# A change to a kernel

A Trainium2 kernel in Tile. Each change is traced through the code before it is run; then its result is given, and at the end why.

## The inputs

From the reference program:

~~~python
D_MODEL = 1024
BATCH = 1
SEQ = 1024
DEPTH = 1
CTX_LEN = 256
GRID_W = 64
RET_HEADS = 4
RET_DK = 128
RET_DV = 128
RET_QK = RET_HEADS * RET_DK
RET_V = RET_HEADS * RET_DV
DIFF_HEADS = 4
DIFF_HD = 64
DIFF_DV = 2 * DIFF_HD
DIFF_QK = DIFF_HEADS * 2 * DIFF_HD
DIFF_V = DIFF_HEADS * DIFF_DV
MIX_WIDTH = RET_V + DIFF_V
IN_COLS = 2 * RET_QK + 2 * RET_V + 2 * DIFF_QK + DIFF_V
D_FF = 2816
CONV_WIDTH = 3
CHUNK = 128
Q_BLOCK = 128
ROPE_BASE = 10000.0
EPS = 1e-6
GN_EPS = 1e-5
N_MOD = 6
kernel_name = "hybrid_retention_diffattn_dit_layer"
_drawn_inputs = setup_inputs
def setup_inputs(seed: int = 0) -> dict:
    key = jax.random.key(seed)
    ks = jax.random.split(key, 20)
    f32 = jnp.float32
    D = D_MODEL
    a = 5.0 + jnp.arange(RET_HEADS, dtype=f32)
    base_logit = jnp.log(2.0 ** a - 1.0)
    return {
        "x": jax.random.normal(ks[0], (BATCH, SEQ, D), f32),
        "c": jax.random.normal(ks[1], (BATCH, D), f32),
        "ctx": jax.random.normal(ks[2], (BATCH, CTX_LEN, D), f32),
        "c_ctx": jax.random.normal(ks[3], (D,), f32),
        "w_mod": jax.random.normal(ks[4], (DEPTH, D, N_MOD * D), f32) * (0.5 * D ** -0.5),
        "b_mod": jax.random.normal(ks[5], (DEPTH, N_MOD * D), f32) * 0.02,
        "norm1_g": 1.0 + 0.02 * jax.random.normal(ks[6], (DEPTH, D), f32),
        "w_in": jax.random.normal(ks[7], (DEPTH, D, IN_COLS), f32) * D ** -0.5,
        "ret_decay_logit": base_logit[None, None, :] + 0.1 * jax.random.normal(ks[8], (DEPTH, 2, RET_HEADS), f32),
        "ret_gn_g": 1.0 + 0.02 * jax.random.normal(ks[9], (DEPTH, 2, RET_V), f32),
        "diff_lambda": 0.1 * jax.random.normal(ks[10], (DEPTH, 4, DIFF_HD), f32),
        "diff_subln_g": 1.0 + 0.02 * jax.random.normal(ks[11], (DEPTH, DIFF_V), f32),
        "w_out": jax.random.normal(ks[12], (DEPTH, MIX_WIDTH, D), f32) * MIX_WIDTH ** -0.5,
        "norm2_g": 1.0 + 0.02 * jax.random.normal(ks[13], (DEPTH, D), f32),
        "w_up": jax.random.normal(ks[14], (DEPTH, D, 2 * D_FF), f32) * D ** -0.5,
        "conv_w": jax.random.normal(ks[15], (DEPTH, CONV_WIDTH, 2 * D_FF), f32) * CONV_WIDTH ** -0.5,
        "conv_b": 0.02 * jax.random.normal(ks[16], (DEPTH, 2 * D_FF), f32),
        "w_down": jax.random.normal(ks[17], (DEPTH, D_FF, D), f32) * D_FF ** -0.5,
        "final_g": 1.0 + 0.02 * jax.random.normal(ks[18], (D,), f32),
    }
def setup_inputs(seed=0):
    import zlib
    import numpy as np
    out = dict(_drawn_inputs(seed))
    spreads = {}
    factors = {'norm1_g': 6.214,
     'ret_gn_g': 8.0,
     'diff_lambda': 5.072,
     'diff_subln_g': 8.0,
     'norm2_g': 8.0,
     'conv_b': 8.0,
     'final_g': 2.903}
    for name, (base, spread) in spreads.items():
        noise = np.random.default_rng([zlib.crc32(name.encode()), seed]).standard_normal(out[name].shape)
        drawn = base * np.exp(spread * noise) if base else spread * noise
        out[name] = __import__('jax').numpy.asarray(drawn.astype(out[name].dtype))
    for name, factor in factors.items():
        out[name] = (out[name] * factor).astype(out[name].dtype)
    return out
~~~

## The kernel

This version passes the check below. Parts that the changes do not touch are left out, as marked.

~~~python
import itertools
from contextlib import ExitStack, nullcontext
import concourse.bass as bass
import concourse.tile as tile
from concourse import mybir
from concourse._compat import with_exitstack
F32 = mybir.dt.float32
F32R = mybir.dt.float32r
BF16 = mybir.dt.bfloat16
AF = mybir.ActivationFunctionType
ALU = mybir.AluOpType
AX = mybir.AxisListType
PSUM = bass.MemoryType.PSUM
DRAM = bass.MemoryType.DRAM
P = 128
D = 1024
KD = D // P
L = 1024
NT = L // P
LC = 256
NTC = LC // P
LK = LC + L
NKT = LK // P
H = 4
DFF = 2816
NF = DFF // P
EPS = 1e-6
GN_EPS = 1e-5
LAMBDA_INIT = 0.2
RET_SCALE = 128.0 ** -0.5
DIFF_SCALE = 64.0 ** -0.5
COL_C = 0
COL_BMOD = 16
COL_N1 = 64
COL_N2 = 72
COL_SUB = 80
COL_CW = 84
COL_CB = COL_CW + 132
NCOLS = COL_CB + 44
SQP = float(P) ** 0.5
K_ID = 0
K_REL = K_ID + P
K_Q = K_REL + 2 * H * P
K_M = K_Q + 2 * H * P
K_K = K_M + 2 * P
NCONST = K_K + 2 * H
R_BMOD = 0
R_GN = 6144
R_FG = R_GN + 1024
R_DEC = R_FG + 1024
R_LAM = R_DEC + 8
TAIL = 3
EARLY = ("S1", "M1", "S0", "M0", "E1", "E0", "R", "C")
# ... lines 54 to 59 stand in the diff
@with_exitstack
def kernel_body(
    ctx: ExitStack,
    tc: tile.TileContext,
    x: bass.AP,
    ctxt: bass.AP,
    cols: bass.AP,
    rows: bass.AP,
    consts: bass.AP,
    rope: bass.AP,
    w_mod: bass.AP,
    w_mod2: bass.AP,
    w_in: bass.AP,
    w_out: bass.AP,
    w_up: bass.AP,
    w_down: bass.AP,
    out: bass.AP,
):
    nc = tc.nc
    mm = nc.tensor.matmul
    kp = ctx.enter_context(tc.tile_pool(name="kp", bufs=1))
    edge = ctx.enter_context(tc.tile_pool(name="edge", bufs=1, side="right"))
    dr = ctx.enter_context(tc.tile_pool(name="dr", bufs=1, space=DRAM))
    cl = kp.tile([P, NCOLS], F32, name="cl")
    nc.sync.dma_start(out=cl, in_=cols)
    def pad(pool, n):
        nc.vector.memset(pool.tile([P, n // 4], F32, name="pad", bufs=1), 0.0)
    pad(kp, 96)
    pad(edge, 224)
    ident = kp.tile([P, P], F32, name="ident")
    mhalf = kp.tile([P, 32], F32, name="mhalf")
    nc.vector.memset(mhalf, -0.5)
    ones = kp.tile([P, P], F32, name="ones")
    nc.vector.memset(ones, 1.0)
    def rsqrt(out_ap, in_ap, mul, eps, n):
        nc.vector.tensor_scalar(out=out_ap, in0=in_ap, scalar1=mul, scalar2=eps, op0=ALU.mult, op1=ALU.add)
        nc.gpsimd.tensor_tensor(out=out_ap, in0=out_ap, in1=mhalf[:, :n], op=ALU.pow)
    def order_only(ins, before):
        tc.add_manual_dep(ins, before.name, mybir.DependencyInfo(mybir.DependencyClass.NoSync, mybir.DependencyReason.DATA), reason="order")
    def in_order(start):
        last = {}
        for ins in nc.cur_bb.bb.instructions[start:]:
            if ins.engine not in FORCE:
                continue
            if ins.engine in last:
                order_only(ins, last[ins.engine])
            last[ins.engine] = ins
    def passes(ps, lt, rt, first, last, more=False):
        lh, ll = lt
        rh, rl = rt
        mm(ps, lh, rh, start=first, stop=False, skip_group_check=more)
        mm(ps, lh, rl, start=False, stop=False, skip_group_check=more)
        return mm(ps, ll, rh, start=False, stop=last, skip_group_check=more)
    rk_d = [dr.tile([P, L], F32, name=f"rk{h}") for h in range(H)]
    kvg_d = [dr.tile([P, H, 3, 2, P], F32, name=f"kvg{g}") for g in range(NKT // 2)]
    g1_d = dr.tile([P, D], F32, name="g1d")
    g2_d = dr.tile([P, D], F32, name="g2d")
    dq_d = [dr.tile([64, 2, 2, L], F32, name=f"dq{h}") for h in range(H)]
    dk_d = [dr.tile([64, 2, 2, LK], F32, name=f"dk{h}") for h in range(H)]
    dv_d = dr.tile([LK, 512], F32, name="dvd")
    x1_d = [dr.tile([P, D], F32, name=f"x1d{t}") for t in range(NT)]
    M = NF // 2
    a_d = [[dr.tile([P, 2, 512], F32, name=f"ad{i}_{m}") for m in range(M)] for i in range(3)]
    a_d.append([dr.tile([P, 2, 512], F32, name=f"ad3_{m}") for m in range((M + 1) // 2)])
    yr_d = [dr.tile([P, 2, H, 512], F32, name=f"yrd{i}") for i in range(2)]
    m2 = kp.tile([P, 2, KD], F32, name="m2")
    nlam = kp.tile([P, 1], F32, name="nlam")
    subg = kp.tile([P, H], F32, name="subg")
    aload = ctx.enter_context(ExitStack())
    with ExitStack() as p1:
        pctx = p1.enter_context(ExitStack())
        first = ExitStack()
        xr = first.enter_context(tc.tile_pool(name="xr", bufs=1, side="right"))
        hp = p1.enter_context(tc.tile_pool(name="hp", bufs=1))
        psx = p1.enter_context(ExitStack())
        pst = psx.enter_context(tc.tile_pool(name="pst1", bufs=3, space=PSUM, side="right"))
        psl = p1.enter_context(ExitStack())
        ps_a = psl.enter_context(tc.tile_pool(name="psa1", bufs=2, space=PSUM))
        psbS = psx.enter_context(ExitStack())
        ps_b = psbS.enter_context(tc.tile_pool(name="psb1", bufs=3, space=PSUM))
# ... lines 140 to 160 left out
        def stream_parts(b):
# ... lines 162 to 165 left out
            def get(k, c0, c1):
                return tuple(t[:, k % 2, c0:c1] for t in sl[k // 2])
            return get, more
        def stream_block(b):
            get, more = stream_parts(b)
            for _ in range(KD // 2):
                more()
            return get
# ... lines 174 to 193 left out
        class Pair:
# ... lines 195 to 233 left out
            def turn(self, behind=None):
                pt = tr_tile([P, 2, P], "pyt")
                for s in range(2):
                    ins = nc.tensor.transpose(pt[:, s, :], self.y[:, s, :], ident)
                    if behind is not None:
                        order_only(ins.ins, behind.ins)
# ... lines 240 to 244 left out
        states_at, last_y, turned_q, newest, newest_reads = {}, [], {}, [], []
        def states(heads):
# ... lines 247 to 263 left out
            for i, (h, d, g, cs) in enumerate(seq):
                if i % len(one) == 0:
                    states_at[h] = [rt.tile([P, NT, P], F32, name=f"S{e}") for e in range(2)]
                    last, made = [None, None], [-2, -2]
# ... lines 268 to 274 left out
                for c in cs:
                    made[d] += 1
                    k = made[d] if made[d] >= 0 else NT - 1
# ... lines 278 to 354 left out
        def rotated(pt, dst, rtab, blk, scale, col0, h, hf, eng=nc.vector):
# ... lines 356 to 365 left out
            newest_reads[:] = reads
# ... lines 367 to 382 left out
        def transposed(wget, dst, rtab, blk, scale, col0, order, nat=False, eng=nc.vector):
            todo = None
            for h, hf in order:
# ... lines 386 to 437 left out
        with ExitStack() as p0:
# ... lines 439 to 519 left out
            begin = len(nc.cur_bb.bb.instructions)
# ... lines 521 to 568 left out
            for k in range(KD):
# ... lines 570 to 626 left out
                if k == 5:
                    first.close()
# ... lines 629 to 759 left out
        n_units = NT * H
        units = {}
        class Unit:
# ... lines 763 to 782 left out
                nc.vector.scalar_tensor_tensor(out=self.r, in0=self.r, scalar=self.s[:, 0:1], in1=nlam, op0=ALU.mult, op1=ALU.mult)
            def combine(self):
                nc.vector.scalar_tensor_tensor(out=self.p[0], in0=self.p[1], scalar=self.r, in1=self.p[0], op0=ALU.mult, op1=ALU.add)
            def turn(self, g):
                self.pt[g] = psa.tile([P, 4, P], F32, name="pt", tag="s", bufs=2)
                for i in range(min(4, NKT - 4 * g)):
                    nc.tensor.transpose(self.pt[g][:, i, :], self.p[0][:, (4 * g + i) * P : (4 * g + i + 1) * P], ident)
            def turned(self, g):
                if self.aT is None:
                    self.aT = at.tile([P, NKT, P], F32, name="aT")
                n = min(4, NKT - 4 * g)
                nc.scalar.copy(self.aT[:, 4 * g : 4 * g + n, :], self.pt[g][:, :n, :])
            def values(self, g):
                if g == 0:
                    self.pv = psa.tile([P, P], F32, name="pv", tag="s", bufs=2)
                for c in range(4 * g, min(4 * g + 4, NKT)):
                    mm(self.pv, self.aT[:, c, :], self.v[:, c, :], start=(c == 0), stop=(c == NKT - 1))
            def out(self):
                self.o = at.tile([P, P], F32, name="oa")
                nc.scalar.copy(self.o, self.pv)
            def square(self):
                self.ss = at.tile([P, 1], F32, name="ssa")
                jk = at.tile([P, P], BF16, name="jka")
                nc.scalar.activation(jk, self.o, AF.Square, accum_out=self.ss)
                self.e = at.tile([P, 1], F32, name="e")
                nc.gpsimd.tensor_tensor(out=self.e, in0=self.s[:, 0:1], in1=self.s[:, 0:1], op=ALU.mult)
            def rstd(self):
                nc.vector.scalar_tensor_tensor(out=self.ss, in0=self.e, scalar=EPS * P, in1=self.ss, op0=ALU.mult, op1=ALU.add)
                self.pool_ins = nc.gpsimd.tensor_tensor(out=self.ss, in0=self.ss, in1=mhalf[:, :1], op=ALU.pow)
            def norm(self):
                nc.scalar.activation(self.o, self.o, AF.Copy, scale=self.ss)
            def final(self):
                self.hi, self.lo = (yT[a][self.qt // 4][:, H + self.h, self.qt % 4 * P : (self.qt % 4 + 1) * P] for a in range(2))
                self.py = psa.tile([P, P], F32, name="pty", tag="s", bufs=2)
                nc.tensor.transpose(self.py, self.o, ident)
            def high(self):
                nc.scalar.activation(self.hi, self.py, AF.Copy, scale=self.gain)
            def low(self):
                nc.vector.scalar_tensor_tensor(out=self.lo, in0=self.py, scalar=self.gain, in1=r32(self.hi), op0=ALU.mult, op1=ALU.subtract)
            def run(self, op):
                f, *g = op
                getattr(self, OPS[f])(*(int(x) for x in g))
        cur = {}
        def load(i):
            h, qt = divmod(i, NT)
            eng, ms = nc.gpsimd, ((1, 2), (0, 1)) if i == 0 else ((0, 2),)
            if qt % 4 == 0:
                cur["q"] = alq.tile([P, 2, 2, 4 * P], F32R, name="qhl")
            if qt == 0:
                cur["k"] = alk.tile([P, 2, LK], F32R, name="ks")
            for m0, m1 in ms:
                for a in range(2):
                    if qt % 4 == 0:
                        eng.dma_start(out=cur["q"][a * 64 : (a + 1) * 64, m0:m1], in_=dq_d[h][:, m0:m1, :, qt * P : (qt + 4) * P])
                for a in range(2):
                    if qt == 0:
                        eng.dma_start(out=cur["k"][a * 64 : (a + 1) * 64, m0:m1], in_=dk_d[h].rearrange("p m a l -> p a m l")[:, a, m0:m1])
            if qt == 0:
                cur["v"] = alv.tile([P, NKT, P], F32, name="va")
                last_va[:] = [eng.dma_start(out=cur["v"], in_=dv_d[:, h * P : (h + 1) * P].rearrange("(c p) e -> p c e", p=P))]
            return dict(cur)
        warm = al.tile([P, 64], F32, name="warm", bufs=1)
        nc.scalar.activation(warm[:, 0:1], nlam, AF.Exp)
        fore, last_va, made = [], [], {}
        for i in range(3):
            with tc.issue_after(last_y[0].ins):
                fore.append(load(i))
        def early():
            for _ in range(15):
                yield
            for u in range(2):
                units[u] = Unit(u)
                vars(units[u]).update(fore[u])
            for u, op in FIRST:
                at = len(nc.cur_bb.bb.instructions)
                units[u].run(op)
                made[u, op] = nc.cur_bb.bb.instructions[at:]
            order_only(made[0, "R"][0], made[1, "M0"][0])
        beside(early(), 1.0)
        transposed(wg, dq_d, rtab, 32, -DIFF_SCALE, 0, by_head[-TAIL:], eng=nc.gpsimd)
# ... lines 863 to 870 stand in the diff
    ctx_y = ctx.enter_context(ExitStack())
    ypb = ctx_y.enter_context(tc.tile_pool(name="ypb", bufs=1))
    yT = [[p.tile([P, KD, 512], F32R, name=f"yT{a}{i}") for i, p in enumerate((ypa, ypb))] for a in range(2)]
    ctx_wo = ctx.enter_context(ExitStack())
    wo = ctx_wo.enter_context(tc.tile_pool(name="wo", bufs=1))
    g1 = wo.tile([P, D], F32, name="g1")
    def out_weights(n, sl, eng=nc.sync, low=nc.vector, lag=0):
        raws = []
        for k in range(KD + lag):
            if k < KD:
                raw = wo.tile([P, 512], F32, name="woraw", bufs=4)
                eng.dma_start(out=raw, in_=w_out[n][:, k, :])
                raws.append(raw)
            yield
            if k >= lag:
                whi = wo.tile([P, 512], F32R, name="wohi", bufs=9)
                wlo = wo.tile([P, 512], F32R, name="wolo", bufs=9)
                nc.scalar.copy(whi, raws[k - lag])
                low.tensor_tensor(out=wlo, in0=raws[k - lag], in1=r32(whi), op=ALU.subtract)
                sl.append((whi, wlo))
    wo_first = []
    wo_gen = out_weights(0, wo_first, nc.gpsimd, nc.gpsimd, 2)
    with ExitStack() as p2:
        at = p2.enter_context(tc.tile_pool(name="at", bufs=2))
        psa = p2.enter_context(tc.tile_pool(name="psa", bufs=1, space=PSUM))
        psa.tile([P, 4, P], F32, name="skip", tag="s", bufs=2)
        start = len(nc.cur_bb.bb.instructions)
        order = sorted(TAU.items(), key=lambda it: it[1] % 1.0)
        for n in range(n_units + 8):
            if 1 < n < n_units:
                units[n] = Unit(n)
                vars(units[n]).update(fore[n])
            if n == 9:
                with tc.issue_after(units[n - 5].pool_ins.ins):
                    nc.gpsimd.dma_start(out=g1, in_=g1_d)
            if n in (8, 10, 12, 14):
# ... lines 907 to 916 stand in the diff
            if n + 3 < n_units:
# ... lines 918 to 923 stand in the diff
    wst = ctx_r.enter_context(tc.tile_pool(name="wst", bufs=2, side="right"))
    wop = ctx_r.enter_context(tc.tile_pool(name="wop", bufs=6, side="right"))
    psA = ctx_r.enter_context(tc.tile_pool(name="psA", bufs=4, space=PSUM))
    def split_op(src, after=None):
        hi = wop.tile([P, 4, P], F32R, name="whi")
        lo = wop.tile([P, 4, P], F32R, name="wlo")
        cast = nc.scalar.copy(hi, src)
        if after is not None:
            order_only(cast.ins, after.ins)
        nc.vector.tensor_tensor(out=lo, in0=src, in1=r32(hi), op=ALU.subtract)
        return hi, lo
    def raw_load(name, src, o=None):
        o = wst.tile([P, KD, P], F32, name=name) if o is None else o
        nc.sync.dma_start(out=o, in_=src)
        return o
    def product(ps, op, tt, first):
        hi, lo = op
        for k in range(4):
            passes(ps, (hi[:, k, :], lo[:, k, :]), (tt[0][:, k, :], tt[1][:, k, :]), first and k == 0, k == 3, not first)
            tick()
    B11, B21, B22, T1 = [tuple(yT[a][i][:, c : c + 4, :] for a in range(2)) for i, c in ((0, 0), (0, 4), (1, 0), (1, 4))]
    keptp = ctx.enter_context(ExitStack())
    x1k = keptp.enter_context(tc.tile_pool(name="x1k", bufs=1, side="right", reuse_waits="tile"))
    rawp = ExitStack()
    x1hp = rawp.enter_context(tc.tile_pool(name="x1h", bufs=1, side="right"))
    rwp = rawp.enter_context(tc.tile_pool(name="rwp", bufs=1, side="right"))
    pstS = ExitStack()
    pst = pstS.enter_context(tc.tile_pool(name="pst3", bufs=2, space=PSUM, side="right"))
    x1lS = ExitStack()
    x1lp = x1lS.enter_context(tc.tile_pool(name="x1l", bufs=1, side="right"))
    xo = x1lS.enter_context(tc.tile_pool(name="xo", bufs=1, side="right"))
    x1 = [(x1lp if t < 4 else x1hp).tile([P, D], F32, name=f"x1_{t}") for t in range(NT - 1)]
    x1.append(x1k.tile([P, D], F32, name="x1_7"))
    raw0 = rwp.tile([P, KD, 512], F32, name="raw0")
    sm2 = rwp.tile([P, 64], F32, name="sm2")
    for t in range(NT):
        nc.sync.dma_start(out=x1[t], in_=x[t * P : (t + 1) * P, :])
    def norm2(t):
        sq = xo.tile([P, D], BF16, name="sq2")
        nc.scalar.activation(sq, x1[t], AF.Square, accum_out=sm2[:, t : t + 1])
        rsqrt(sm2[:, t : t + 1], sm2[:, t : t + 1], 1.0 / D, EPS, 1)
        if t == 0:
            nc.scalar.activation(sm2[:, 32:33], sm2[:, 0:1], AF.Silu)
        for c in (0, 512):
            nc.vector.tensor_scalar(out=x1[t][:, c : c + 512], in0=x1[t][:, c : c + 512], scalar1=sm2[:, t : t + 1], scalar2=None, op0=ALU.mult)
    def turned(hf, d, raw, on_act):
        pt = pst.tile([P, 512], F32, name="pt3", tag="tr")
        for i in range(4):
            nc.tensor.transpose(pt[:, i * P : (i + 1) * P], x1[4 * hf + i][:, d * P : (d + 1) * P], ident)
        if on_act:
            nc.scalar.activation(raw, pt, AF.Identity, scale=m2[:, 1, d : d + 1], bias=m2[:, 0, d : d + 1])
        else:
            nc.vector.tensor_scalar(out=raw, in0=pt, scalar1=m2[:, 1, d : d + 1], scalar2=m2[:, 0, d : d + 1], op0=ALU.mult, op1=ALU.add)
    def split_to(src, tt, c):
        nc.scalar.copy(tt[0][:, c, :], src)
        nc.vector.tensor_tensor(out=tt[1][:, c, :], in0=src, in1=r32(tt[0][:, c, :]), op=ALU.subtract)
    def turned0():
        for d in range(KD):
            turned(0, d, raw0[:, d, :], d % 2 == 0)
            split_to(raw0[:, d, :], (B11, B21)[d // 4], d % 4)
            yield
    NPRE = 3
    NSUM = 2
    def up_load(j):
        if j == NSUM:
            b = raw_load("wrb", w_up[j + NF], x1[NT - 1].rearrange("p (k l) -> p k l", k=KD))
            return raw_load("wra", w_up[j]), b
        return raw_load("wra", w_up[j]), raw_load("wrb", w_up[j + NF])
    def sums_in_place(a, b):
        a1, a2, b1, b2 = a[:, 0:4, :], a[:, 4:8, :], b[:, 0:4, :], b[:, 4:8, :]
        nc.gpsimd.tensor_tensor(out=b1, in0=b1, in1=b2, op=ALU.add)
        nc.gpsimd.tensor_tensor(out=a1, in0=b1, in1=a1, op=ALU.subtract)
        nc.gpsimd.tensor_tensor(out=a2, in0=a2, in1=a1, op=ALU.subtract)
    with ExitStack() as p3:
        ps = p3.enter_context(tc.tile_pool(name="ps3", bufs=2, space=PSUM))
        for n in range(2):
            sl = wo_first if n == 0 else []
            for _ in wo_gen if n == 0 else out_weights(n, sl):
                pass
            for t in range(NT):
# ... lines 1004 to 1026 left out
    tpp = ctx_t.enter_context(tc.tile_pool(name="tpp", bufs=1, reuse_waits="tile"))
    cmb = ctx_t.enter_context(tc.tile_pool(name="cmb", bufs=1, reuse_waits="tile"))
    psB = ctx_r.enter_context(tc.tile_pool(name="psB", bufs=2, space=PSUM))
    T2, T3, T4 = [tuple(tpp.tile([P, 4, 512], F32R, name=f"T{i}{a}") for a in range(2)) for i in (2, 3, 4)]
    tmpS = ExitStack()
    tmpT = tmpS.enter_context(tc.tile_pool(name="tmpT", bufs=1, side="right"))
    def turned1():
# ... lines 1034 to 1049 left out
        for c in range(4):
            b11, b21 = raw0[:, c, :], raw0[:, c + 4, :]
            split_to(b11, T2, c)
# ... lines 1053 to 1056 left out
        return (next(bank_cycle) if pool is None else pool).tile([P, 512], F32, name=name, tag="bank")
# ... lines 1058 to 1075 left out
    chain, second, first, fifth, third = {}, {}, {}, {}, {}
# ... lines 1077 to 1079 left out
    for j in range(NPRE):
# ... lines 1081 to 1084 left out
        if j < 2:
            split_ahead += [split_op(ops[i][("p5", "p3")[j]]) for i in range(NSUM)]
            first[j] = first_sum(chain[j], second[j])
# ... lines 1088 to 1100 left out
    with ExitStack() as p4:
# ... lines 1102 to 1109 left out
        held, copied = {}, []
# ... lines 1111 to 1127 left out
        class Block:
# ... lines 1129 to 1133 left out
            def begin(self):
# ... lines 1135 to 1141 left out
                self.ua = first[j] if j in first else first_sum(self.chain, second[j])
                self.ub = up.tile([P, L], F32, name="ub")
            def middle(self):
                j = self.j
                product(self.chain, self.op("p6"), T2, False)
# ... lines 1147 to 1162 left out
            def gated(self, after=None):
# ... lines 1164 to 1166 left out
                if after is not None:
                    order_only(silu.ins, after.ins)
# ... lines 1169 to 1186 left out
        C = 512
# ... lines 1188 to 1192 left out
        def step(pd, a, b, first, last, more=False, ts=range(4)):
            for t in ts:
                passes(pd[t], tuple(g[:, t * P : (t + 1) * P] for g in a), b, first, last, more)
        c1 = [bank(f"c1_{t}", psB if t < 2 else psC) for t in range(4)]
        c2 = [bank(f"c2_{t}", psA) for t in range(4)]
        for m in range(2):
            pa = flat(raw_load("wra", a_d[0][m].rearrange("p c (a b) -> p (c a) b", b=P)))
            pb = wst.tile([P, KD, P], F32, name="wrb")
            for r in range(2):
                nc.sync.dma_start(out=pb[:, 4 * r : 4 * r + 4, :], in_=w_down[2 * m + r][:, :C].rearrange("p (a b) -> p a b", b=P))
            pb = flat(pb)
            for i, cc in enumerate((c1, c2)):
                step(cc, split1(pa[:, i * C : (i + 1) * C]), split1(pb[:, i * C : (i + 1) * C]), m == 0, False)
# ... lines 1206 to 1210 left out
    with ExitStack() as p5:
# ... lines 1212 to 1214 left out
        slots = itertools.cycle(("wra", "wrb"))
        def a_pair(i, m, n=2, alone=False):
# ... lines 1217 to 1219 left out
            raw = flat(raw)[:, : n * C]
            if alone:
                return [split1(raw[:, c * C : (c + 1) * C]) for c in range(n)]
            o = dop.tile([P, 2, 2 * C], F32R, name="ghl")
            nc.scalar.copy(o[:, 0, : n * C], raw)
            nc.vector.tensor_tensor(out=o[:, 1, : n * C], in0=raw, in1=r32(o[:, 0, : n * C]), op=ALU.subtract)
            return [tuple(o[:, a, c * C : (c + 1) * C] for a in range(2)) for c in range(n)]
        def less(o, a, b):
            nc.vector.tensor_tensor(out=o, in0=a, in1=b, op=ALU.subtract)
        def resident(dtype):
            return wres.tile([P, C], dtype, name="W", bufs=4 * M)
# ... lines 1231 to 1233 left out
        def load_W(m, c):
            for r in range(2):
                W[m, r, c] = resident(F32)
                nc.sync.dma_start(out=W[m, r, c], in_=w_down[2 * m + r][:, c * C : (c + 1) * C])
# ... lines 1238 to 1253 left out
        halves = [slice(0, C), slice(C, D)]
# ... lines 1255 to 1261 left out
        def old_row(t, c):
            xt = fin.tile([P, C], F32, name="x1t", bufs=4)
            nc.sync.dma_start(out=xt, in_=x1_d[t][:, halves[c]])
            return xt
        def squares(t, cols, i):
            n = cols.stop - cols.start
            jk = fin.tile([P, C], BF16, name="jk", bufs=2)
# ... lines 1269 to 1274 left out
        def gated_more(pd, r):
            tmps = [fin.tile([P, C], F32, name="more", bufs=4) for _ in range(4)]
            for t in range(4):
                nc.vector.tensor_tensor(out=tmps[t], in0=pd[t], in1=g2bc[:, C:], op=ALU.mult)
            return [(4 * r + t, tmps[t]) for t in range(4)]
        def add_more(t, tmp):
            dst = acc[t][:, C:]
# ... lines 1282 to 1314 left out
        for m in range(M):
# ... lines 1316 to 1323 left out
            if m < NT:
                t = (m + 4) % NT
                gated_row(t, halves[1], acc[t][:, C:], old_row(t, 1))
            if 2 <= m < 6:
                gated_row(m - 2, halves[0], acc[m - 2][:, :C], old_row(m - 2, 0))
# ... lines 1329 to 1333 left out
        def rows_before(m):
            if m < 4:
# ... lines 1336 to 1339 left out
                dst = acc[4 + m][:, C:]
                nc.vector.tensor_tensor(out=dst, in0=dst, in1=fg[:, C:], op=ALU.mult)
# ... lines 1342 to 1351 left out
        more = fin.tile([P, C], F32, name="more", bufs=4)
        def finish(r):
            nc.scalar.activation(acc[r][:, C:], acc[r][:, C:], AF.Copy, scale=sm4[:, r, 3:4])
            (nc.scalar if r == NT - 1 else nc.sync).dma_start(out=out[r * P : (r + 1) * P, C:], in_=acc[r][:, C:])
            scaled(r, 0, C)
        begin = len(nc.cur_bb.bb.instructions)
# ... lines 1358 to 1369 left out
        for n in range(2):
            part = slice(n * C // 2, (n + 1) * C // 2)
            for i, (a, b) in enumerate(late_ops):
                passes(c2[n][:, : C // 2], tuple(g[:, 3 * P :] for g in a), tuple(g[:, part] for g in b), i == 0, i == 3)
            gated_row(NT - 1, part, c2[n][:, : C // 2], acc[NT - 1][:, part], more[:, part])
# ... lines 1375 to 1449 left out
~~~

## The check

Each version is built for the chip and then run in the instruction-level simulator with its race detector on. The run must end, and the outputs must be finite and agree with the reference within bounds. A version can fail by a data race, a semaphore race, a deadlock, NaN or inf, wrong values, a read of memory that it has not written, or a refusal by the build. The simulator fills memory that was never written with NaN and refuses most reads of bytes that still belong to an earlier tile. Tile gives a tile its slot at its first write; tiles of one tag take their slots in the order in which the code first writes them, while other ready work may be reordered; a deadlock over slots is found when the kernel is built. The race detector takes semaphore waits and drains, with what follows from them, as order. Queue order serves between TensorE's matmuls and transposes, except in the row-tile case below; on another engine it does not order a compute instruction's write after an earlier compute instruction's read, whatever the distance. It also counts as data races, when nothing orders them, two engines on one PSUM bank and 32-partition quadrant, reads included; two matmuls from different row tiles of one tiling mode into one bank and quadrant; and two Pool instructions in which different Q7 cores both read or both write the same 16 partitions, the cores being counted from each operand's start partition. A wait on an engine's compute instruction covers its earlier compute instructions. Most reads of SBUF or PSUM bytes last written under another tensor's name are refused, padding included.

## Change 1, to the kernel above

~~~diff
--- before.py
+++ after.py
@@ -54,6 +54,7 @@
 FIRST = [(0, op) for op in EARLY[:6]] + [(1, op) for op in EARLY[:4]] + [(0, op) for op in EARLY[6:]] + [(1, op) for op in EARLY[4:]]
 OPS = dict(S="scores", M="least", E="exp", R="ratio", C="combine", T="turn", K="turned", V="values", O="out", Q="square", f="rstd", n="norm", Y="final", h="high", l="low")
 TAU = dict(S0=0.6383, M0=1.1607, E0=1.3358, S1=0.0000, M1=0.2496, E1=0.5394, R=1.5264, C=1.9075, T0=2.7282, K0=2.9894, T1=2.0034, K1=2.3845, T2=2.5020, K2=2.8031, V0=3.2166, V1=3.3979, V2=3.4379, O=3.5960, Q=3.7453, f=4.1465, n=4.3243, Y=4.9985, h=5.1177, l=5.1770)
+MOVED = {("S1", 2): [("S0", 2)], ("S0", 2): [], ("E1", 2): [("K1", 0), ("T2", 0)], ("K1", 0): [], ("T2", 0): [], ("T0", 0): [], ("K0", 0): [], ("S1", 3): [("T0", 0)], ("M1", 3): [("K0", 0)]}
 FORCE = (mybir.EngineType.PE, mybir.EngineType.DVE, mybir.EngineType.Activation, mybir.EngineType.SP)
 def r32(ap):
     return ap.bitcast(F32)
@@ -863,8 +864,7 @@
         beside(iter(()), 0.0)
         for ins in newest_reads[:2]:
             order_only(ins.ins, made[1, "E0"][0])
-        order_only(newest_reads[2].ins, made[1, "M0"][0])
-        order_only(made[0, "C"][0], newest_reads[2].ins)
+        order_only(made[1, "C"][0], newest_reads[2].ins)
         psl.close()
     ctx_ya = ctx.enter_context(ExitStack())
     ypa = ctx_ya.enter_context(tc.tile_pool(name="ypa", bufs=1))
@@ -907,10 +907,14 @@
                 a, i = divmod(n // 2 - 4, 2)
                 with tc.issue_after(units[n - 5].pool_ins.ins):
                     nc.gpsimd.dma_start(out=yT[a][i][:, 0:H, :], in_=yr_d[i][:, a])
-            for op, t in order if n != 2 else sorted(order, key=lambda it: it[0] != "S1" and 1 + (it[0] != "S0")):
+            for op, t in order:
                 u = n - int(t)
-                if 0 <= u < n_units and (u > 1 or op not in EARLY):
+                if 0 <= u < n_units and (u > 1 or op not in EARLY) and MOVED.get((op, u), True):
+                    first = len(nc.cur_bb.bb.instructions)
                     units[u].run(op)
+                    made[u, op] = nc.cur_bb.bb.instructions[first:]
+                for o, v in MOVED.get((op, u), ()):
+                    units[v].run(o)
                 if op == "f" and n >= 12:
                     with tc.issue_after(units[min(n - 6, n_units - 1)].pool_ins.ins):
                         next(wo_gen, None)
@@ -918,6 +922,8 @@
                 after = units[n - 5].pool_ins if n >= 5 else last_va[0]
                 with tc.issue_after(after.ins):
                     fore.append(load(n + 3))
+        order_only(made[2, "M1"][0], made[0, "C"][0])
+        order_only(newest_reads[2].ins, made[2, "M1"][0])
         in_order(start)
     aload.close()
     ctx_r = ctx.enter_context(ExitStack())
~~~

### Trace

1. The diff, hunk by hunk.
   - `MOVED` maps an (op, unit) to the ops run right after it. An empty list marks an op to be skipped at its own place.
   - In p1, `newest_reads[2]` no longer follows `made[1, "M0"]`, and `made[1, "C"]` instead of `made[0, "C"]` follows `newest_reads[2]`.
   - The p2 loop loses the special sort for n == 2, gains the `MOVED` filter and records `made[u, op]`. This re-places S0(2), K1(0), T2(0), T0(0) and K0(0), which use PSUM tag "s" (bufs=2) and unit 0's `aT`.
   - After the loop, M1(2) follows C(0), and `newest_reads[2]` follows M1(2).
   - No shape or pool size changes.

2. Names. `made` is the dict set at `fore, last_va, made = [], [], {}`. The other `made` sits inside `def states` and is local to it. `FIRST` covers all of EARLY for units 0 and 1, because the slices `[:6]`, `[:4]`, `[6:]`, `[4:]` give (0, all) and (1, all). So `made[1, "C"]` and `made[0, "C"]` exist. `first` shadows the ExitStack, but `first.close()` ran back in p1, and `first` is rebound at `chain, second, first, ...` before the Block code uses it. These names close.

3. Order of ops within one n, by `it[1] % 1.0`, with the unit lag in brackets: S1(0), T1(2), h(5), f(4), M0(1), l(5), V0(3), M1(0), n(4), E0(1), K1(2), V1(3), V2(3), T2(2), R(1), E1(0), O(3), S0(0), T0(2), Q(3), K2(2), C(1), K0(2), Y(4). The key neighbours are V0 at .2166 and M1 at .2496.

4. Trip n = 2, new code. Units 0 and 1 skip EARLY ops.
   - S1(2) runs, then S0(2) through `MOVED`.
   - T1(0) runs, then M1(2), so `made[2, "M1"]` exists.
   - K1(0) is falsy in `MOVED` and skipped; T2(0) likewise.
   - E1(2) runs, followed by K1(0) and T2(0).
   - S0(2) and T0(0) are skipped, K2(0) runs, and K0(0) is skipped.
   
   K2(0) reads `pt[2]`, which T2(0) has just written, and K1(0) allocates `aT`. So `aT[:, 4:8]` and `aT[:, 8:10]` are written here and `aT[:, 0:4]` is not. `MOVED` is keyed by unit, so every other unit keeps its places. Each moved op runs exactly once, provided its anchor runs.

5. Trip n = 3.
   - S1(3) runs, followed by T0(0).
   - T1(1) and M0(2) follow.
   - V0 has u = 3 − 3 = 0. V0(0) is not in EARLY and not in `MOVED`, so it runs here.
   - Then M1(3) runs, followed by K0(0) from `("M1", 3): [("K0", 0)]`.
   - Later come K1(1), V1(0), V2(0) and so on.
   
   Question: does V0(0) need what K0(0) writes? `values(0)` loops c = 0..3 with `mm(self.pv, self.aT[:, c, :], ...)`. `turned(0)` is `nc.scalar.copy(self.aT[:, 4 * g : 4 * g + n, :], ...)` with g = 0, n = 4, so it writes exactly `aT[:, 0:4]`. The reader is therefore issued before its writer. In the old order K0(0) came at the end of n = 2, a trip before V0(0).

6. What the dependency tracking makes of that. Dependencies follow code order, so V0(0) gets no read-after-write on K0(0). K0(0) instead gets a write-after-read on V0(0): it may not write `aT[:, 0:4]` until V0(0)'s four matmuls have read it.

7. Slots of tag "s", two banks, by first writes. `skip` is never written and so takes no slot.
   - T1(0) takes slot A, released after K1(0).
   - T2(0) takes slot B, released after K2(0).
   - T0(0) takes A after K1(0).
   - T1(1) takes B after K2(0).
   - V0(0) needs a slot for `pv` as the fifth writer. A is held by `pt[0]` of unit 0, whose only reader is K0(0). B is held by `pt[1]` of unit 1, whose reader is K1(1).
   
   Whether the scores also use this tag stands in left-out lines; that could only raise the demand.

8. Can either slot be freed before V0(0)? A needs K0(0), and K0(0) waits for V0(0) by step 6. B needs K1(1), an ACT copy written after K0(0). `in_order(start)` chains every instruction of one engine in `FORCE`, which includes `Activation`, so K1(1) follows K0(0). Both routes return to V0(0). The cycle is V0(0) → slot → K0(0) (or K1(1) → K0(0)) → V0(0).

9. Could other work break it? PE is also in `FORCE`, so no later matmul passes V0(0), and none would free these slots anyway. T0(0) and T1(1) precede V0(0) in the PE chain, so both banks are taken before V0(0) is reached. `pv` cannot take a bank elsewhere, because the tag has `bufs=2`. The cycle does not depend on timing.

10. The manual edges. M1(2) after C(0), and C(1) after `newest_reads[2]` after M1(2), give C(0) → M1(2) → `newest_reads[2]` → C(1). No printed edge runs back from C(1) to M1(2): S1(2) needs `cur` loads and a score bank. Whether that bank depends on the tile that `newest_reads[2]` reads stands in left-out lines, and the verdict does not need it. `order_only` is a NoSync edge and adds no semaphore.

11. Trip n = 4 and the last trips (n up to n_units + 7) have no `MOVED` keys and run the steady order: T1, V0, T2, T0, Y alternate banks after K0, l, K1, O, K2. That closes.

12. Weighing. Two consequences come from one misplaced op, K0(0) behind V0(0). If V0(0) could issue, it would read unwritten `aT[:, 0:4]`, a refused read. The slot cycle stops it from issuing on any schedule, however, and slot cycles are found during the build, before the simulator could meet the read. The forecast is a deadlock over the two tag-"s" banks, with the unwritten read as the lesser alternative.

Verdict before the run: it deadlocks (chance of passing: 3 in 100).

### Result

The version deadlocked.

~~~text
DeadlockException: Deadlock detected!
Tile pv_4501 (needed by I-4502, InstMatmult from kernel.py::800) is waiting for a slot of tag 's' of pool 'psa' (bufs=2); all of that tag's slots are held by pt_4490, pt_4495.
If the tiles on a line above must be live at the same time, raise bufs= for their tag or give some of them another tag.
  line 1452, in kernel: with tile.TileContext(nc) as tc:
~~~

## Trying a fix

Steps 5 to 8 found this: `pv_4501`, needed by I-4502, is V0(0)'s tile; `pt_4490` is T0(0)'s, `pt_4495` T1(1)'s. K0(0) must precede V0(0). Anchoring it on M0(2) supplies that after T0(0), keeping the other moves and the Activation order.

~~~diff
--- before.py
+++ after.py
@@ -55,5 +55,5 @@
 OPS = dict(S="scores", M="least", E="exp", R="ratio", C="combine", T="turn", K="turned", V="values", O="out", Q="square", f="rstd", n="norm", Y="final", h="high", l="low")
 TAU = dict(S0=0.6383, M0=1.1607, E0=1.3358, S1=0.0000, M1=0.2496, E1=0.5394, R=1.5264, C=1.9075, T0=2.7282, K0=2.9894, T1=2.0034, K1=2.3845, T2=2.5020, K2=2.8031, V0=3.2166, V1=3.3979, V2=3.4379, O=3.5960, Q=3.7453, f=4.1465, n=4.3243, Y=4.9985, h=5.1177, l=5.1770)
-MOVED = {("S1", 2): [("S0", 2)], ("S0", 2): [], ("E1", 2): [("K1", 0), ("T2", 0)], ("K1", 0): [], ("T2", 0): [], ("T0", 0): [], ("K0", 0): [], ("S1", 3): [("T0", 0)], ("M1", 3): [("K0", 0)]}
+MOVED = {("S1", 2): [("S0", 2)], ("S0", 2): [], ("E1", 2): [("K1", 0), ("T2", 0)], ("K1", 0): [], ("T2", 0): [], ("T0", 0): [], ("K0", 0): [], ("S1", 3): [("T0", 0)], ("M0", 2): [("K0", 0)]}
 FORCE = (mybir.EngineType.PE, mybir.EngineType.DVE, mybir.EngineType.Activation, mybir.EngineType.SP)
 def r32(ap):
~~~

In trip 3 the order becomes S1(3), T0(0), T1(1), M0(2), K0(0), V0(0). K0(0) fills `aT[:, 0:4]` and frees T0(0)'s bank for `pv`; K1(1) later frees the other. Each unit-0 op still runs once, and the PE, DVE and Activation chains keep their order. No tile or byte is added. The remaining risk is a second fault behind the first, likely in the new manual edges or left-out lines, but the build already got past T1(1). Chance of passing: 90 in 100.

The patched version passed the check.

The pass confirms that writing K0(0) ahead of V0(0) removes the slot cycle, and that the kept edges and other moves build and run; the patched version was not run on a chip. It cures the fault. Only the `("M1", 3)` anchor is given up; the new one leaves K0(0)'s place among the Activation copies unchanged. Whether the Activation chain as a whole keeps its order, as the try says, rests on the left-out body of `least`, since K0(0) is now written before M1(3). T1(1), also between T0(0) and V0(0), would serve as anchor. No run tested the change's hunks singly.

## Why change 1 failed

Dependencies and first writes within a tag follow the order in which the code writes the ops. A copy that fills a tile and frees a bank must therefore be written before the op that reads the tile and needs a bank of the same tag. The first-write rule is a settled rule of the check. Before the change K0(0), at .9894 of trip n = 2, stood a trip ahead of V0(0); the special sort for that trip moved only S1 and S0 to the front.

On a chip. The build stops while the instructions are being ordered, so no program exists and nothing reaches a chip.

The trace in hindsight. The forecast was right. Step 5 decided it by running trip n = 3 in sorted order and finding V0(0) ahead of K0(0); steps 6 to 8 turned that into the slot cycle. Two side remarks are too wide. Step 1 counts S0(2) among the ops that use tag "s" and unit 0's `aT`, but S0(2) belongs to unit 2, and the tag of its scores stands in left-out lines. Step 11's list of releases is that of the steady trips: in trip n = 4 no Y has run before, so no `l` frees a bank for V0(1), which follows K0(1), while T1(2) follows K2(1). The message does not say which units own the two `pt` tiles; steps 7 and 8 name them from the code, and the match is likely. The unwritten read in step 12 is the same misplacement; the patched version does not have it. Step 10's added edges also stand in the patched version, so the doubt left open there is settled for the check.

To carry over. When an op is re-placed in a software-pipelined loop, sort the whole trip by its keys and confirm each copy that fills a tile and frees a bank is written before the op that reads the tile and needs a bank of the same tag.
